# A change to a kernel

A Trainium2 kernel in Tile. Each change is traced through the code before it is run; then its result is given, and at the end why.

## The inputs

From the reference program:

~~~python
D_MODEL = 1024
BATCH = 1
SEQ = 128
DEPTH = 2
DEC_BATCH = 1
DEC_SEQ = 512
PAST_LEN = 128
GRID_W = 64
EPS = 1e-6
MLA_HEADS = 8
MLA_NOPE = 64
MLA_ROPE = 32
MLA_QK = MLA_NOPE + MLA_ROPE
MLA_V = 64
MLA_Q_RANK = 384
MLA_KV_RANK = 256
MLA_WIDTH = MLA_HEADS * MLA_V
ROPE_THETA = 10000.0
ATTN_BLOCK = 128
GDN_HEADS = 4
GDN_DK = 128
GDN_DV = 128
GDN_KW = GDN_HEADS * GDN_DK
GDN_VW = GDN_HEADS * GDN_DV
GDN_CHUNK = 64
CONV_W = 5
CM_GROUPS = 4
CM_CHUNK = 128
CM_WIDTH = 512
CM_GW = CM_WIDTH // CM_GROUPS
N_BRANCH = 3
BRANCH_W = 512
SPLIT_SIZES = (MLA_Q_RANK, MLA_KV_RANK, MLA_ROPE, MLA_WIDTH,
               2 * GDN_KW + GDN_VW, 2 * GDN_HEADS, 2 * GDN_HEADS, GDN_VW,
               CM_WIDTH, CM_WIDTH, CM_WIDTH, N_BRANCH * D_MODEL)
D_IN = sum(SPLIT_SIZES)
kernel_name = "hybrid_mla_gdn_chunkmlp_prefix_diffusion_step"
~~~

The reference program's inputs, by name, type and shape:

~~~text
x_prompt: float32 [1, 128, 1024]
x_sample: float32 [1, 512, 1024]
cache_ckv: float32 [1, 2, 128, 256]
cache_krope: float32 [1, 2, 128, 32]
state_gdn: float32 [1, 2, 2, 4, 128, 128]
c: float32 [1, 1024]
c_ctx: float32 [1024]
norm_g: float32 [2, 1024]
w_mod: float32 [2, 1024, 3072]
b_mod: float32 [2, 3072]
w_in: float32 [2, 1024, 7856]
q_a_norm: float32 [2, 384]
w_uq: float32 [2, 384, 768]
kv_a_norm: float32 [2, 256]
w_ukv: float32 [2, 256, 1024]
q_norm: float32 [2, 96]
k_norm: float32 [2, 96]
conv_w: float32 [2, 5, 1536]
a_log: float32 [2, 2, 4]
dt_bias: float32 [2, 2, 4]
gdn_onorm: float32 [2, 128]
cm_ln_g: float32 [2, 512]
cm_ln_b: float32 [2, 512]
w_s: float32 [2, 4, 128, 128]
b_s: float32 [2, 4, 128]
w_branch: float32 [2, 3, 512, 1024]
w_o: float32 [2, 1024, 1024]
~~~

## The kernel

This version passes the check below. Parts that the changes do not touch are left out, as marked.

~~~python
from contextlib import ExitStack
import concourse.bass as bass
import concourse.tile as tile
from concourse import mybir
from concourse._compat import with_exitstack
F32 = mybir.dt.float32
F32R = mybir.dt.float32r
I32 = mybir.dt.int32
AF = mybir.ActivationFunctionType
ALU = mybir.AluOpType
AX = mybir.AxisListType
PSUM = bass.MemoryType.PSUM
P = 128
NT = 640
NL = 512
HF = 320
KM = 8
DEPTH = 2
NB = {"G": 13, "V": 3, "qkv": 8, "C": 5, "D": 6, "ld": 1, "th": 4, "iv": 7, "Q": 8, "R": 12, "raw": 3, "hi": 3, "lo": 3}
EPS = 1e-6
HP = 100000
QK_SCALE = 96.0 ** -0.5
GELU_C = 0.7978845608028654
GELU_A = 0.044715
B_CQ, B_CKV, B_ZA, B_QKV, B_ZB, B_CU, B_CV, B_ZC, B_GL = 0, 3, 5, 9, 21, 25, 29, 33, 37
BLOCK_COLS = (
    [128 * j for j in range(3)]
    + [384 + 128 * j for j in range(2)]
    + [672 + 128 * j for j in range(4)]
    + [1184 + 128 * j for j in range(12)]
    + [2736 + 128 * j for j in range(4)]
    + [3248 + 128 * j for j in range(4)]
    + [3760 + 128 * j for j in range(4)]
    + [4272 + 128 * j for j in range(4)]
    + [4784 + 128 * j for j in range(24)]
)
class Kern:
    pass
@with_exitstack
def trunk_kernel(ctx: ExitStack, tc: tile.TileContext, a, o, depth=DEPTH, dump=None):
    nc = tc.nc
    V, S, G, PE = nc.vector, nc.scalar, nc.gpsimd, nc.tensor
    const = ctx.enter_context(tc.tile_pool(name="const", bufs=1))
    lay = ctx.enter_context(tc.tile_pool(name="lay", bufs=2))
    sb = ctx.enter_context(tc.tile_pool(name="sb", bufs=2))
    ps = ctx.enter_context(tc.tile_pool(name="ps", bufs=2, space=PSUM))
    uid = [0]
    def T(shape, tag, dt=F32, bufs=None, pool=None):
        uid[0] += 1
        kw = {} if bufs is None else {"bufs": bufs}
        return (pool or sb).tile(shape, dt, tag=tag, name=f"{tag}_{uid[0]}", **kw)
    def pdense():
        return T([P, 512], "dn", pool=ps, bufs=2)
    def pnorm():
        return T([P, 512], "p2", pool=ps, bufs=2)
    def p1():
        return T([P, 512], "mm", pool=ps, bufs=2)
    def p2():
        return T([P, 1024], "p2", pool=ps, bufs=2)
    def X(tag, shape, dt=F32):
        return T(shape, tag, dt, bufs=NB[tag])
    def rsqrt(v, y, w):
        V.tensor_scalar(w.bitcast(I32), v.bitcast(I32), 1, None, ALU.logical_shift_right)
        V.tensor_scalar(y.bitcast(I32), w.bitcast(I32), -1.0, float(0x5F3759DF), ALU.mult, ALU.add)
        for _ in range(3):
            V.tensor_tensor(w, v, y, ALU.mult)
            V.scalar_tensor_tensor(w, w, -0.5, y, ALU.mult, ALU.mult)
            V.scalar_tensor_tensor(y, w, 1.5, y, ALU.add, ALU.mult)
        return y
    def R(shape):
        return X("R", shape)
    def dbg(name, t):
        if dump and name in dump:
            nc.sync.dma_start(dump[name], t)
    def cload(name, shape):
        t = T(shape, "c_" + name, pool=const)
        nc.sync.dma_start(t, a[name])
        return t
    cc = cload("cc", [P, KM, 2])
    sel = cload("sel", [P, 2])
    ident = cload("ident", [P, P])
    dram = ctx.enter_context(tc.tile_pool(name="dram", bufs=1, space=bass.MemoryType.DRAM))
    xt = [None] * KM
    xsrc = [a["xT"][:, k, :] for k in range(KM)]
    masks = T([P, 5, P], "c_masks", pool=const)
    LE, GE, GT, LT, ONE = range(5)
    m01 = T([P, 2], "c_m01", pool=const)
    i16 = T([P, 16], "c_i16", pool=const)
    msk16 = T([P, 2, 32], "c_msk16", pool=const)
    cos = T([P, 6, 32], "c_cos", pool=const)
    sin = T([P, 6, 32], "c_sin", pool=const)
    ropeT = T([P, NT], "c_ropeT", pool=const)
    s32 = T([P, KM, 32], "c_s32", pool=const)
    V.memset(s32, 0.0)
    cth = T([P, KM, 2], "c_cth", pool=const)
    S.activation(cth, cc, AF.Tanh, scale=0.5)
    V.scalar_tensor_tensor(cth, cth, 1.0, cc, ALU.add, ALU.mult)
    V.tensor_scalar(s32[:, :, 0:2], cth, 0.5, None, ALU.mult)
    def wload(src):
        w = X("raw", [P, 512])
        nc.sync.dma_start(w[:, 0 : src.shape[1]], src)
        return w
    def split_w(w, hi, lo):
        S.copy(hi, w)
        V.tensor_tensor(lo, w, hi, ALU.subtract)
    def wsplit(src, m=P):
        n = src.shape[1]
        w, hi, lo = wload(src), X("hi", [P, 512], F32R), X("lo", [P, 512], F32R)
        with tc.high_priority(HP):
            split_w(w[:, 0:n], hi[:, 0:n], lo[:, 0:n])
        return [(hi[:, c : c + m], lo[:, c : c + m]) for c in range(0, n, m)]
    def mm3(out, ah, al, bh, bl, start, stop):
        PE.matmul(out, ah, bh, start=start, stop=False)
        PE.matmul(out, ah, bl, start=False, stop=False)
        PE.matmul(out, al, bh, start=False, stop=stop)
    def dense(wk, xh, xl, evac, m=P):
        for hf in range(2):
            acc = pdense()
            cs = slice(hf * HF, hf * HF + HF)
            for k, (wh, wl) in enumerate(wk):
                mm3(acc[0:m, 0:HF], wh, wl, xh[k][:, cs], xl[k][:, cs], k == 0, k == len(wk) - 1)
            with tc.high_priority(HP):
                evac(acc[0:m, 0:HF], hf * HF, hf * HF + HF)
    class Mod:
        def __init__(self, l):
            self.l = l
            self.bm = T([P, 24], "bmod", pool=lay)
            nc.sync.dma_start(self.bm, a["b_mod"][l])
            self.ng = T([P, KM], "normg", pool=lay)
            nc.sync.dma_start(self.ng, a["norm_g"][l])
            self.raw = T([P, 24, 2], "mod", pool=lay)
            self.todo = []
            self.sc = T([P, KM, 2], "scale", pool=lay)
            self.gate = T([P, KM, 2], "gate", pool=lay)
        def block(self, j, tag, psum=p2):
            acc = psum()
            for hf in range(2):
                w = X(tag, [P, 4, P])
                nc.sync.dma_start(w, a["w_mod"][self.l, j, hf])
                for q in range(4):
                    PE.matmul(acc[32 * q : 32 * q + 32, 0:P], s32[:, 4 * hf + q, :], w[:, q, :], start=(hf == 0), stop=(hf == 1), tile_position=(0, 32 * q))
            rows = T([P, P], "mrow", bufs=2)
            V.tensor_copy(rows, acc[:, 0:P])
            self.todo.append((j, rows))
            if len(self.todo) > 1:
                self.finish()
        def flush(self):
            while self.todo:
                self.finish()
        def finish(self):
            j, rows = self.todo.pop(0)
            pm = p1()
            PE.matmul(pm[:, 0:2], rows, sel, start=True, stop=True)
            m = self.raw[:, j, :]
            V.tensor_scalar(m, pm[:, 0:2], self.bm[:, j : j + 1], None, ALU.add)
            k = j % 8
            if j // 8 == 1:
                V.tensor_scalar(self.sc[:, k, :], m, 1.0, self.ng[:, k : k + 1], ALU.add, ALU.mult)
            if j // 8 == 2:
                V.tensor_scalar(self.gate[:, k, :], m, 0.25, None, ALU.mult)
    STREAMS = ((0, NL, 0), (NL, NT, 1))
    def norm_add(k):
        if k == 0:
            nsum[0] = X("C", [P, NT])
        sq = nsum[0] if k == 0 else X("C", [P, NT])
        S.activation(sq, xt[k], AF.Square)
        if 0 < k < KM - 1:
            V.tensor_tensor(nsum[0], nsum[0], sq, ALU.add)
        return sq
    def norm_end(sq):
# ... lines 171 to 178 left out
        for t in range(5):
            PE.matmul(prs[:, t * P : (t + 1) * P], rstd[:, t : t + 1].broadcast_to([P, P]), ident, start=True, stop=True)
        rs = X("C", [P, NT])
        S.copy(rs, prs[:, 0:NT])
        return rs
    def make_h(rs, md, k):
        n, full = X("qkv", [P, NT]), X("qkv", [P, NT])
        hi = T([P, NT], f"hh{k}", F32R, bufs=1)
        lo = T([P, NT], f"hl{k}", F32R, bufs=1)
        V.tensor_tensor(n, xt[k], rs, ALU.mult)
        for c0, c1, s in STREAMS:
            S.activation(full[:, c0:c1], n[:, c0:c1], AF.Identity, scale=md.sc[:, k, s : s + 1], bias=md.raw[:, k, s : s + 1])
        S.copy(hi, full)
        V.tensor_tensor(lo, full, hi, ALU.subtract)
        return hi, lo
    def tanh2(psrc, tag="th"):
        t = X("th", [P, HF])
        S.activation(t, psrc, AF.Tanh, scale=0.5)
        return t
    def split2(f):
        hi = X("qkv", [P, NT], F32R)
        S.copy(hi, f)
        lo = X("qkv", [P, NT], F32R)
        V.tensor_tensor(lo, f, hi, ALU.subtract)
        return hi, lo
    def scratch():
        uid[0] += 1
        return dram.tile([P, NT], F32, tag=f"sp{uid[0]}", name=f"sp{uid[0]}")
    def spill(t):
        d_ = scratch()
        nc.sync.dma_start(d_, t)
        return d_
    mods = []
    nsum = [None]
    def layer(l, md, hh, hl, fill):
        K = Kern()
        def lvec(name, shape, src=None):
            t = T(shape, "l_" + name, pool=lay)
            nc.sync.dma_start(t, a[name][l] if src is None else src)
            return t
        def win(b, evac):
            dense(wsplit(a["w_in"][l, b, 0]) + wsplit(a["w_in"][l, b, 1]), hh, hl, evac)
# ... lines 221 to 223 left out
        for t in range(5):
            PE.transpose(pt[:, 48 * t : 48 * t + 48], smallT[:, t * P : (t + 1) * P], ident[0:48, 0:48])
        tok = T([P, 5, 48], "tok", bufs=1)
        V.tensor_copy(tok, pt[:, 0:240].rearrange("p (a b) -> p a b", b=48))
# ... lines 228 to 250 left out
        V.tensor_tensor(acc, acc, za, ALU.mult)
        V.tensor_scalar(xa, xa, 0.0, None, ALU.max)
        V.tensor_tensor(acc, acc, xa, ALU.add)
        g = T([P, 5, 8], "g_g", bufs=1)
# ... lines 255 to 263 left out
        E = T([P, 5, 5, 8], "g_E", bufs=1)
# ... lines 265 to 271 left out
        def conv_block(j, outs):
# ... lines 273 to 276 left out
            def evac(acc, c0, c1):
                if c0 == 0:
                    S.copy(buf[:, 2:322], acc)
                else:
                    S.copy(buf[:, 322:514], acc[:, 0:192])
                    S.copy(buf[:, 518:646], acc[:, 192:320])
# ... lines 283 to 285 left out
            for w in range(1, 5):
                V.scalar_tensor_tensor(cv, buf[:, w : w + 644], convw[:, j, w : w + 1], cv, ALU.mult, ALU.add)
            th = X("C", [P, 644])
            S.activation(th, cv, AF.Tanh, scale=0.5)
            V.scalar_tensor_tensor(outs[0], th[:, 0:512], 1.0, cv[:, 0:512], ALU.add, ALU.mult)
            V.scalar_tensor_tensor(outs[1], th[:, 516:644], 1.0, cv[:, 516:644], ALU.add, ALU.mult)
        brB = []
        def qkv_head(h):
            out = []
            for j in (h, 4 + h, 8 + h):
                t = X("qkv", [P, 5, P])
                conv_block(j, (t[:, 0:4, :], t[:, 4, :]))
                out.append(t)
            return out
        def gdn_head(h, qT, kT, vT):
# ... lines 301 to 312 left out
            ssq = T([P, 2, 5], "ssq", bufs=2)
            for w, src in ((0, qT), (1, kT)):
                pk = p2()
                for t in range(5):
                    PE.transpose(pk[:, t * P : (t + 1) * P], src[:, t, :], ident)
                for t in range(5):
                    S.activation(junk, pk[:, t * P : (t + 1) * P], AF.Square, accum_out=ssq[:, w, t : t + 1])
# ... lines 320 to 335 left out
            for t in range(5):
                PE.transpose(pv[:, t * P : (t + 1) * P], vT[:, t, :], ident)
            vt = X("G", [P, 5, P])
            V.tensor_tensor(vt, pv[:, 0:640].rearrange("p (a b) -> p a b", b=P), ir.unsqueeze(2).broadcast_to([P, 5, P]), ALU.mult)
# ... lines 340 to 342 left out
            for t in range(5):
                PE.matmul(pgq[:, t * P : (t + 1) * P], kT[:, t, :], qT[:, t, :], start=True, stop=True)
            for t in range(5):
                PE.matmul(pgk[:, t * P : (t + 1) * P], kT[:, t, :], kT[:, t, :], start=True, stop=True)
            V.tensor_tensor(at[1], v5(pgq), Bc, ALU.mult)
            V.tensor_tensor(Bc, v5(pgk), Bc, ALU.mult)
# ... lines 349 to 351 left out
            Y = inverse(Bc, br2)
# ... lines 353 to 360 left out
            for d in range(2):
                s0 = T([P, P], "Q", bufs=NB["Q"])
                nc.sync.dma_start(s0, a["state"][l, d, h])
                st.append(s0)
            zdone = [0] * 5
            def vnew(d, t, rp):
                pvn = p1()
                PE.matmul(pvn[:, 0:P], Y[d][:, t, :], rp, start=True, stop=True)
                vs = None
                if t != (3, 0)[d]:
                    vs = X("Q", [P, P])
                    S.activation(vs, pvn[:, 0:P], AF.Copy, scale=res[:, d, t : t + 1])
                S.activation(vn[d][:, t, :], pvn[:, 0:P], AF.Copy, scale=br2[:, d, t : t + 1])
                return vs
            def att_out(t, acc_z):
                po = p1()
                PE.matmul(po[:, 0:P], at[0][:, t, :], vn[0][:, t, :], start=True, stop=False)
                PE.matmul(po[:, 0:P], at[1][:, t, :], vn[1][:, t, :], start=False, stop=True)
                if acc_z:
                    V.tensor_tensor(z[:, t, :], po[:, 0:P], z[:, t, :], ALU.add)
                else:
                    V.tensor_copy(z[:, t, :], po[:, 0:P])
            for d in range(2):
                vs = vnew(d, 4, vt[:, 4, :])
                pc = p1()
                PE.matmul(pc[:, 0:P], kt_[:, 4, :], vs, start=True, stop=True)
                sc_ = T([P, P], "Q", bufs=NB["Q"])
                S.copy(sc_, pc[:, 0:P])
                nc.sync.dma_start(o["new_state"][l, d, h], sc_)
            att_out(4, False)
            for step in range(4):
                for d in range(2):
                    t = step if d == 0 else 3 - step
                    col = 4 * d + h
                    pks = p1()
                    PE.matmul(pks[:, 0:P], kT[:, t, :], st[d], start=True, stop=True)
                    PE.matmul(pks[:, P : 2 * P], qT[:, t, :], st[d], start=True, stop=True)
                    rp = T([P, P], "Q", bufs=NB["Q"])
                    V.scalar_tensor_tensor(rp, pks[:, 0:P], nE[:, d, t, col : col + 1], vt[:, t, :], ALU.mult, ALU.add)
                    if zdone[t] == 0:
                        S.activation(z[:, t, :], pks[:, P : 2 * P], AF.Copy, scale=E[:, d, t, col : col + 1])
                    else:
                        V.scalar_tensor_tensor(z[:, t, :], pks[:, P : 2 * P], E[:, d, t, col : col + 1], z[:, t, :], ALU.mult, ALU.add)
                    vs = vnew(d, t, rp)
                    if step < 3:
                        pkv = p1()
                        PE.matmul(pkv[:, 0:P], kt_[:, t, :], vs, start=True, stop=True)
                        sn = T([P, P], "Q", bufs=NB["Q"])
                        V.scalar_tensor_tensor(sn, st[d], E[:, 4, t, col : col + 1], pkv[:, 0:P], ALU.mult, ALU.add)
                        st[d] = sn
# ... lines 411 to 413 left out
            ssz = T([P, 5], "ssz", bufs=2)
            junk = T([P, P], "Q", bufs=NB["Q"])
            for t in range(5):
                S.activation(junk, z[:, t, :], AF.Square, accum_out=ssz[:, t : t + 1])
# ... lines 418 to 429 left out
            for t0, t1 in ((0, 4), (4, 5)):
                n = (t1 - t0) * P
                pz = p1()
                for t in range(t0, t1):
                    PE.transpose(pz[:, (t - t0) * P : (t - t0 + 1) * P], z[:, t, :], ident)
                S.activation(z[:, t0:t1, :].rearrange("p a b -> p (a b)"), pz[:, 0:n], AF.Copy, scale=onorm[:, 0:1])
            brB.append(spill(z.rearrange("p a b -> p (a b)")))
        def inverse(B, br2):
            u4 = lambda t_: t_.rearrange("p (d a) b -> p d a b", d=2)
            Br = X("iv", [P, 5, 32])
            for q in range(4):
                qs = slice(32 * q, 32 * q + 32)
                S.copy(Br[qs], B[qs, :, qs])
            B32 = X("iv", [P, 10, 32])
            V.tensor_tensor(u4(B32), Br.unsqueeze(1).broadcast_to([P, 2, 5, 32]), br2.unsqueeze(3).broadcast_to([P, 2, 5, 32]), ALU.mult)
            Bd = X("iv", [P, 10, 16])
            V.tensor_scalar(Bd, B32[:, :, 0:16], m01[:, 0:1], None, ALU.mult)
            V.scalar_tensor_tensor(Bd, B32[:, :, 16:32], m01[:, 1:2], Bd, ALU.mult, ALU.add)
            MIR = [16 * (j // 16) + 15 - j % 16 for j in range(32)]
            B16 = X("iv", [P, 5, 16])
            V.stream_shuffle(B16, Bd[:, 5:10, 15::-1], MIR)
            V.tensor_copy(Bd[:, 5:10], B16)
            Y16 = X("iv", [P, 10, 16])
            S.copy(Y16, i16.unsqueeze(1).broadcast_to([P, 10, 16]))
            for s in range(15):
                n = 15 - s
                sh = X("iv", [P, 10, 16])
                V.stream_shuffle(sh[:, :, 0:n], Bd[:, :, s + 1 : 16], [16 * (j // 16) + s for j in range(32)])
                V.tensor_tensor(sh[:, :, 0:n], sh[:, :, 0:n], Y16[:, :, s : s + 1].broadcast_to([P, 10, n]), ALU.mult)
                V.tensor_tensor(Y16[:, :, s + 1 : 16], Y16[:, :, s + 1 : 16], sh[:, :, 0:n], ALU.subtract)
            Ym = X("iv", [P, 5, 16])
            V.stream_shuffle(Ym, Y16[:, 5:10, 15::-1], MIR)
            Ya = X("iv", [P, 10, 32])
            for c in range(2):
                cs = slice(16 * c, 16 * c + 16)
                S.activation(Ya[:, 0:5, cs], Y16[:, 0:5], AF.Copy, scale=m01[:, c : c + 1])
                S.activation(Ya[:, 5:10, cs], Ym, AF.Copy, scale=m01[:, c : c + 1])
            YaT = X("iv", [P, 10, 32])
            V.transpose(YaT, Ya)
            Bm = X("iv", [P, 10, 32])
            V.tensor_tensor(u4(Bm), u4(B32), msk16.unsqueeze(2).broadcast_to([P, 2, 5, 32]), ALU.mult)
            pa = p2()
            for u in range(10):
                for q in range(4):
                    qs = slice(32 * q, 32 * q + 32)
                    PE.matmul(pa[qs, 32 * u : 32 * u + 32], Bm[qs, u, :], YaT[qs, u, :], start=True, stop=True, tile_position=(32 * q, 32 * q))
            t1 = X("iv", [P, 10, 32])
            S.copy(t1, pa[:, 0:320].rearrange("p (a b) -> p a b", b=32))
            pb = p2()
            for u in range(10):
                for q in range(4):
                    qs = slice(32 * q, 32 * q + 32)
                    PE.matmul(pb[qs, 32 * u : 32 * u + 32], t1[qs, u, :], Ya[qs, u, :], start=True, stop=True, tile_position=(32 * q, 32 * q))
            Y2 = X("iv", [P, 10, 32])
            V.tensor_tensor(Y2, Ya, pb[:, 0:320].rearrange("p (a b) -> p a b", b=32), ALU.subtract)
            Y2T = X("iv", [P, 10, 32])
            V.transpose(Y2T, Y2)
            V.tensor_tensor(u4(Y2T), u4(Y2T), br2.unsqueeze(3).broadcast_to([P, 2, 5, 32]), ALU.mult)
            Y = [X("G", [P, 5, P]), X("G", [P, 5, P])]
            for d in range(2):
                G.memset(Y[d], 0.0)
            YT = X("iv", [P, 5, 64])
            G.memset(YT, 0.0)
            for q in range(4):
                qs = slice(32 * q, 32 * q + 32)
                S.copy(Y[0][qs, :, qs], Y2[qs, 0:5])
                S.copy(Y[1][qs, :, qs], Y2[qs, 5:10])
                d = 0 if q < 2 else 1
                c = 32 * (q % 2)
                S.copy(YT[qs, :, c : c + 32], Y2T[qs, 5 * d : 5 * d + 5, :])
            pc = p2()
            for t in range(5):
                for b in range(2):
                    a0, a1 = 64 * b, 64 * b + 32
                    s0, s1 = slice(a0, a0 + 32), slice(a1, a1 + 32)
                    cs = slice(32 * t, 32 * t + 32)
                    PE.matmul(pc[s1, cs], B[s0, t, s1], Y2T[s0, t, :], start=True, stop=True, tile_position=(a0, a1))
                    PE.matmul(pc[s0, cs], B[s1, t, s0], Y2T[s1, 5 + t, :], start=True, stop=True, tile_position=(a1, a0))
            t2 = X("iv", [P, 5, 32])
            S.copy(t2, pc[:, 0:160].rearrange("p (a b) -> p a b", b=32))
            pd = p2()
            for t in range(5):
# ... lines 512 to 531 left out
            for t in range(5):
                cs = slice(64 * t, 64 * t + 64)
                PE.matmul(pf[up_, cs], B[lo_, t, up_], YT[lo_, t, :], start=True, stop=True, tile_position=(0, 64))
                PE.matmul(pf[lo_, cs], B[up_, t, lo_], YT[up_, t, :], start=True, stop=True, tile_position=(64, 0))
            t3 = X("iv", [P, 5, 64])
            S.copy(t3, pf[:, 0:320].rearrange("p (a b) -> p a b", b=64))
            pg_ = p2()
# ... lines 539 to 545 left out
        def silu_block(b, tag):
            zt = X(tag, [P, NT])
            def evac(acc, c0, c1):
                th = tanh2(acc)
                V.scalar_tensor_tensor(zt[:, c0:c1], th, 1.0, acc, ALU.add, ALU.mult)
            win(b, evac)
            return zt
        def gelu_block(b, tag):
            gt_ = T([P, NT], tag, bufs=1)
            def evac(acc, c0, c1):
                q_ = X("th", [P, HF])
                S.activation(q_, acc, AF.Square)
                V.scalar_tensor_tensor(q_, q_, 1.0 / GELU_A, acc, ALU.add, ALU.mult)
                S.activation(q_, q_, AF.Tanh, scale=GELU_C * GELU_A)
                V.scalar_tensor_tensor(gt_[:, c0:c1], q_, 1.0, acc, ALU.add, ALU.mult)
            win(b, evac)
            return gt_
# ... lines 563 to 575 left out
        with tc.high_priority(HP):
            vnt = []
            mv = T([P, 5, 2], "mv", bufs=1)
            for t in range(5):
                pt = pdense()
                for q in range(4):
                    PE.transpose(pt[:, q * P : (q + 1) * P], gv[q][:, t * P : (t + 1) * P], ident)
                st6 = T([P, 6], "st6", bufs=2)
                V.bn_stats(st6, pt)
# ... lines 585 to 614 left out
        for q in range(4):
            zc = silu_block(B_ZC + q, "D")
            V.tensor_tensor(cu[q], cu[q], zc, ALU.mult)
            for t0, t1 in ((0, 4), (4, 5)):
                n, cs = t1 - t0, slice(t0 * P, t1 * P)
                psv = pdense()
                for t in range(t0, t1):
                    PE.matmul(psv[:, (t - t0) * P : (t - t0 + 1) * P], vnt[t][:, q * P : (q + 1) * P], wsT[:, q, :], start=True, stop=True)
                sv = X("ld", [P, 4, P])
                V.scalar_tensor_tensor(sv[:, 0:n, :], psv[:, 0 : n * P].rearrange("p (a b) -> p a b", b=P), lngh[:, q : q + 1],
                                       b2[:, q, :].unsqueeze(1).broadcast_to([P, n, P]), ALU.mult, ALU.add)
# ... lines 626 to 631 left out
        def mod_fill():
            left[0] -= 1
            for _ in range(-(-len(fill) // (left[0] + 1))):
                u, j = fill.pop(0)
                if u != l:
                    md.flush()
                mods[u].block(j, "G")
        def branch(n, brs):
            bh, bl = [], []
            for q, f in enumerate(brs):
                if n == 0:
                    mod_fill()
                if n < 2:
                    u = X("ld", [P, NT])
                    nc.sync.dma_start(u, f)
                    f = silu_block((B_ZA, B_ZB)[n] + q, "C")
                    V.tensor_tensor(f, f, u, ALU.mult)
                hi, lo = split2(f)
                bh.append(hi)
                bl.append(lo)
            for m in range(KM):
                if n == 0:
                    mod_fill()
                ga = {}
                def ev1(acc, c0, c1):
                    ga[c0] = X("th", [P, HF])
                    S.activation(ga[c0], acc, AF.Tanh, scale=0.5)
                win(B_GL + 8 * n + m, ev1)
                first = len(yacc) <= m
                if first:
                    yacc.append(T([P, NT], f"ya{m}", bufs=1))
                y = yacc[m]
                def ev2(acc, c0, c1):
                    if first:
                        V.scalar_tensor_tensor(y[:, c0:c1], ga[c0], 1.0, acc, ALU.add, ALU.mult)
                    else:
                        V.scalar_tensor_tensor(ga[c0], ga[c0], 1.0, acc, ALU.add, ALU.mult)
                        V.tensor_tensor(y[:, c0:c1], y[:, c0:c1], ga[c0], ALU.add)
# ... lines 670 to 685 left out
        def lowrank(b0, n, norm, tag):
            his, los, sqs = [], [], []
            for j in range(n):
                hi = X("D" if n == 3 else "C", [P, NT], F32R)
                lo = X("D" if n == 3 else "C", [P, NT], F32R)
                sq = X("qkv", [P, NT])
                his.append(hi)
                los.append(lo)
                sqs.append(sq)
                def evac(acc, c0, c1):
                    S.activation(hi[:, c0:c1], acc, AF.Copy, scale=norm[:, j : j + 1])
                    V.scalar_tensor_tensor(lo[:, c0:c1], acc, norm[:, j : j + 1], hi[:, c0:c1], ALU.mult, ALU.subtract)
                    S.activation(sq[:, c0:c1], acc, AF.Square)
                    if tag == "ckv" and c0:
                        S.copy(ckvc[:, j, :], acc[:, 192:320])
# ... lines 701 to 706 left out
            return his, los, pss
        ckvc = T([P, 2, P], "iv", bufs=NB["iv"])
        cqh, cql, pss = lowrank(B_CQ, 3, qa, "cq")
        rqv = R([P, 5])
# ... lines 711 to 716 left out
        rkv = T([P, 6], "rkv", bufs=1)
# ... lines 718 to 724 left out
        pt = p1()
        cks = T([P, 2, P], "iv", bufs=NB["iv"])
        for j in range(2):
            V.tensor_scalar(cks[:, j, :], ckvc[:, j, :], kva[:, j : j + 1], None, ALU.mult)
            PE.transpose(pt[:, j * P : (j + 1) * P], cks[:, j, :], ident)
        nck = T([P, 256], "iv", bufs=NB["iv"])
        V.tensor_scalar(nck, pt[:, 0:256], rkv[:, 4:5], None, ALU.mult)
        nc.sync.dma_start(o["new_ckv"][l], nck)
        cch = T([P, 2, P], "iv", bufs=NB["iv"])
        nc.sync.dma_start(cch, a["cache_ckvT"][l])
        cchh = T([P, 2, P], "iv", F32R, bufs=NB["iv"])
        cchl = T([P, 2, P], "iv", F32R, bufs=NB["iv"])
        for j in range(2):
            S.copy(cchh[:, j, :], cch[:, j, :])
# ... lines 739 to 742 left out
        ksq = T([P, 6, 32], "ksq", bufs=1)
        V.tensor_tensor(ksq, krt, krt, ALU.mult)
        ssr = T([P, 6], "ssr", bufs=1)
        V.tensor_reduce(ssr, ksq, AX.X, ALU.add)
        V.tensor_scalar(ssr, ssr, 1.0 / 96, EPS, ALU.mult, ALU.add)
        krot = T([P, 6, 32], "krot", bufs=1)
        kv4 = krt.rearrange("p t (a b c) -> p (t a) b c", a=2, b=2)
        ko4 = ksq.rearrange("p t (a b c) -> p (t a) b c", a=2, b=2)
        V.tensor_tensor(krot, krt, kcos, ALU.mult)
        s4 = ksin.rearrange("p t (a b c) -> p (t a) b c", a=2, b=2)
        V.tensor_tensor(ko4[:, :, 0, :], kv4[:, :, 1, :], s4[:, :, 0, :], ALU.mult)
        V.tensor_tensor(ko4[:, :, 1, :], kv4[:, :, 0, :], s4[:, :, 1, :], ALU.mult)
        V.tensor_tensor(krot, krot, ksq, ALU.add)
        brA = []
        def awsplit(src, n):
            w, hi, lo = X("G", [P, 576]), X("G", [P, 576], F32R), X("G", [P, 576], F32R)
            nc.sync.dma_start(w[:, 0:n], src)
            split_w(w[:, 0:n], hi[:, 0:n], lo[:, 0:n])
            return hi, lo
        class Pair:
            pass
        h2 = lambda p_: p_.rearrange("p (a b) -> p a b", b=512)[:, :, 0:HF]
        n2 = lambda t_: t_.rearrange("p (a b) -> p a b", b=HF)
        def prep(hp, pr):
            pr.qT = []
            ss = R([P, 2, 5])
            for j in range(2):
                wuh, wul = awsplit(a["w_uq"][l, 2 * hp + j], 384)
                pq = p2()
                for hf in range(2):
                    cs = slice(hf * HF, hf * HF + HF)
                    for k in range(3):
                        ks = slice(k * P, (k + 1) * P)
                        mm3(pq[:, 512 * hf : 512 * hf + HF], wuh[:, ks], wul[:, ks], cqh[k][:, cs], cql[k][:, cs], k == 0, k == 2)
                qf, qh, ql = X("G", [P, NT]), X("G", [P, NT], F32R), X("G", [P, NT], F32R)
                V.scalar_tensor_tensor(n2(qf), h2(pq), qcol[:, 0:1], n2(ropeT), ALU.mult, ALU.mult)
                sq = X("G", [96, NT])
                S.activation(n2(sq), h2(pq)[0:96], AF.Square)
                pss = p1()
                for t in range(5):
                    PE.matmul(pss[:, t : t + 1], sq[:, t * P : (t + 1) * P], ones1[0:96], start=True, stop=True)
                V.tensor_tensor(ss[:, j, :], pss[:, 0:5], rq2, ALU.mult)
                S.copy(qh, qf)
                V.tensor_tensor(ql, qf, qh, ALU.subtract)
                pr.qT.append((qh, ql))
                if j == 0:
                    yield
            V.tensor_scalar(ss, ss, EPS, None, ALU.add)
            rr = rsqrt(ss, R([P, 2, 5]), R([P, 2, 5]))
            pr.scl = T([P, 2, 5], "scl", bufs=2)
            V.scalar_tensor_tensor(pr.scl, rr, QK_SCALE, rq.unsqueeze(1).broadcast_to([P, 2, 5]), ALU.mult, ALU.mult)
            yield
            wkh, wkl = awsplit(a["w_ukv"][l, hp], 512)
            pr.Vt = X("G", [P, 5, 2, 64])
            pr.Vc = X("Q", [P, 2, 64])
            kn = [X("G", [P, 5, P]), X("G", [P, 5, P])]
            knc = X("iv", [P, 2, P])
            for u in range(3):
                pk = p1()
                for t in (2 * u, 2 * u + 1):
                    cs = slice(t * P, (t + 1) * P)
                    o_ = 256 * (t % 2)
                    for j in range(2):
                        js = slice(j * 256, (j + 1) * 256)
                        xh, xl = (ckh[j][:, cs], ckl[j][:, cs]) if t < 5 else (cchh[:, j, :], cchl[:, j, :])
                        mm3(pk[:, o_ : o_ + 256], xh, xl, wkh[:, js], wkl[:, js], j == 0, j == 1)
                p4 = pk.rearrange("p (t h c) -> p t h c", t=2, h=2)
                m = 2 if u < 2 else 1
                ts = slice(2 * u, 2 * u + m)
                for j in range(2):
                    S.copy(kn[j][:, ts, 0:64], p4[:, 0:m, j, 0:64])
                V.tensor_tensor(pr.Vt[:, ts], p4[:, 0:m, :, 64:128], rkv[:, ts].unsqueeze(2).unsqueeze(3).broadcast_to([P, m, 2, 64]), ALU.mult)
                if u == 2:
                    S.copy(knc[:, :, 0:64], p4[:, 1, :, 0:64])
                    S.copy(pr.Vc, p4[:, 1, :, 64:128])
            yield
            ss = R([P, 2, 6])
            for j in range(2):
                sq = X("G", [P, 6, 64])
                S.activation(sq[:, 0:5], kn[j][:, :, 0:64], AF.Square)
                S.activation(sq[:, 5], knc[:, j, 0:64], AF.Square)
                V.tensor_reduce(ss[:, j, :], sq, AX.X, ALU.add)
            bc26 = lambda v: v.unsqueeze(1).broadcast_to([P, 2, 6])
            V.tensor_tensor(ss, ss, bc26(rkv2), ALU.mult)
            V.tensor_tensor(ss, ss, bc26(ssr), ALU.add)
            rr = rsqrt(ss, R([P, 2, 6]), R([P, 2, 6]))
            rn = R([P, 2, 6])
            V.tensor_tensor(rn, rr, bc26(rkv), ALU.mult)
            V.tensor_tensor(knc[:, :, 0:64], knc[:, :, 0:64], rn[:, :, 5:6].broadcast_to([P, 2, 64]), ALU.mult)
            for e in range(2):
                es = slice(64 + 32 * e, 96 + 32 * e)
                V.tensor_tensor(knc[:, :, es], krot[:, 5:6, :].broadcast_to([P, 2, 32]), rr[:, :, 5:6].broadcast_to([P, 2, 32]), ALU.mult)
            pr.kT = []
            kch, kcl = X("iv", [P, 2, P], F32R), X("iv", [P, 2, P], F32R)
            pr.kTc = [(kch[:, j, :], kcl[:, j, :]) for j in range(2)]
            for j in range(2):
                V.tensor_tensor(kn[j][:, :, 0:64], kn[j][:, :, 0:64], rn[:, j, 0:5].unsqueeze(2).broadcast_to([P, 5, 64]), ALU.mult)
                V.tensor_tensor(kn[j][:, :, 64:128].rearrange("p t (e c) -> p t e c", e=2), krot[:, 0:5, :].unsqueeze(2).broadcast_to([P, 5, 2, 32]),
                                rr[:, j, 0:5].unsqueeze(2).unsqueeze(3).broadcast_to([P, 5, 2, 32]), ALU.mult)
                ptk = p2()
                for t in range(5):
                    PE.transpose(ptk[:, t * P : (t + 1) * P], kn[j][:, t, :], ident)
                PE.transpose(ptk[:, 640:768], knc[:, j, :], ident)
                kh, kl = X("G", [P, NT], F32R), X("G", [P, NT], F32R)
                for h_, l_, p_ in ((kh, kl, ptk[:, 0:640]), (kch[:, j, :], kcl[:, j, :], ptk[:, 640:768])):
                    S.copy(h_, p_)
                    V.tensor_tensor(l_, p_, h_, ALU.subtract)
                pr.kT.append((kh, kl))
            yield
        def softmax(src, n, pr, j, t, out):
            mx = T([P, 1], "mx1", bufs=3)
            V.tensor_reduce(mx, src, AX.X, ALU.max)
            sc_ = pr.scl[:, j, t : t + 1]
            V.scalar_tensor_tensor(mx, mx, -1.0, sc_, ALU.mult, ALU.mult)
            ls = T([P, 1], "ls1", bufs=3)
            S.activation(out, src, AF.Exp, scale=sc_, bias=mx[:, 0:1], accum_out=ls[:, 0:1])
            V.reciprocal(ls, ls)
            V.tensor_scalar(out, out, ls[:, 0:1], None, ALU.mult)
        def latent_tile(pr, qt):
            qs = slice(qt * P, (qt + 1) * P)
            PT = []
            for j in range(2):
                psS = p2()
                for u, (a_, b_) in enumerate(((0, 0), (0, 1), (1, 0))):
                    w = pr.qT[j][a_][:, qs]
                    PE.matmul(psS[:, 0:512], w, pr.kT[j][b_][:, 0:512], start=(u == 0), stop=(u == 2))
                    PE.matmul(psS[:, 512:640], w, pr.kTc[j][b_], start=(u == 0), stop=(u == 2))
                pp = X("V", [P, NT])
                softmax(psS[:, 0:640], NT, pr, j, qt, pp)
                pst = p2()
                for kt in range(5):
                    PE.transpose(pst[:, kt * P : (kt + 1) * P], pp[:, kt * P : (kt + 1) * P], ident)
                pT = X("V", [P, 5, P])
                S.copy(pT.rearrange("p a b -> p (a b)"), pst[:, 0:640])
                PT.append(pT)
            po = p1()
            for kt in range(5):
                for e in range(2):
                    es = slice(64 * e, 64 * e + 64)
                    PE.matmul(po[es, 0:P], pr.Vt[:, kt, e, :] if kt < 4 else pr.Vc[:, e, :], PT[e][:, kt, :],
                              start=(kt == 0), stop=(kt == 4), tile_position=(0, 64 * e))
            oa = X("Q", [P, P])
            S.copy(oa, po[:, 0:P])
            nc.sync.dma_start(pr.oa[:, qs], oa)
        def context_tile(pr):
            psc = p1()
            for j in range(2):
                qc, kc = ([v[:, NL:NT] for v in w] for w in (pr.qT[j], pr.kT[j]))
                mm3(psc[:, j * P : (j + 1) * P], qc[0], qc[1], kc[0], kc[1], True, True)
            pc = X("iv", [P, 2, P])
            for j in range(2):
                softmax(psc[:, j * P : (j + 1) * P], P, pr, j, 4, pc[:, j, :])
            ptc = p1()
            for j in range(2):
                PE.transpose(ptc[:, j * P : (j + 1) * P], pc[:, j, :], ident)
            pcT = X("iv", [P, 2, P])
            S.copy(pcT, ptc[:, 0:256].rearrange("p (h c) -> p h c", h=2))
            po = p1()
            for e in range(2):
                es = slice(64 * e, 64 * e + 64)
                PE.matmul(po[es, 0:128], pr.Vt[:, 4, e, :], pcT[:, e, :], start=True, stop=True, tile_position=(0, 64 * e))
            oa = X("Q", [P, P])
            S.copy(oa, po[:, 0:P])
            nc.sync.dma_start(pr.oa[:, NL:NT], oa)
        pairs = [Pair() for _ in range(4)]
        for _ in prep(0, pairs[0]):
            pass
        for hp in range(4):
            pr = pairs[hp]
            pr.oa = scratch()
            nxt = prep(hp + 1, pairs[hp + 1]) if hp < 3 else iter(())
            for qt in range(4):
                latent_tile(pr, qt)
                if qt == 1:
                    context_tile(pr)
                next(nxt, None)
            brA.append(pr.oa)
        branch(2, brC)
        branch(1, brB)
        branch(0, brA)
        for md_ in mods:
            md_.flush()
        yh, yl = [], []
        for k in range(KM):
            hi_ = T([P, NT], f"hh{k}", F32R, bufs=1)
            S.copy(hi_, yacc[k])
            lo_ = T([P, NT], f"hl{k}", F32R, bufs=1)
            V.tensor_tensor(lo_, yacc[k], hi_, ALU.subtract)
            yh.append(hi_)
            yl.append(lo_)
        last = l == depth - 1
        for m in range(KM):
            wk = wsplit(a["w_o"][l, m, 0]) + wsplit(a["w_o"][l, m, 1])
            xo = X("ld", [P, NT])
            nc.sync.dma_start(xo, xsrc[m])
            xn = T([P, NT], f"ya{m}", bufs=1)
            def evac(acc, c0, c1):
                cuts = ((0, c1, 0),) if c0 == 0 else ((c0, NL, 0), (NL, c1, 1))
                for b0, b1, s in cuts:
                    V.scalar_tensor_tensor(xn[:, b0:b1], acc[:, b0 - c0 : b1 - c0], md.gate[:, m, s : s + 1], xo[:, b0:b1], ALU.mult, ALU.add)
            dense(wk, yh, yl, evac)
            if last:
                nc.sync.dma_start(o["y"][:, m, :], xn)
            else:
                xt[m] = xn
                xsrc[m] = spill(xn)
                sq = norm_add(m)
        return None if last else sq
    for k in range(KM):
        xt[k] = T([P, NT], f"ya{k}", bufs=1)
        nc.sync.dma_start(xt[k], a["xT"][:, k, :])
    for name, t in (("masks", masks), ("m01", m01), ("i16", i16), ("msk16", msk16), ("cos", cos), ("sin", sin), ("ropeT", ropeT)):
        nc.sync.dma_start(t, a[name])
    mods.extend(Mod(l) for l in range(depth))
    for k in range(KM):
        sq = norm_add(k)
    rs = norm_end(sq)
    hs = []
    for k in range(KM):
        mods[0].block(k, "G")
        mods[0].block(8 + k, "G", pdense)
        if k:
            hs.append(make_h(rs, mods[0], k - 1))
    mods[0].flush()
    hs.append(make_h(rs, mods[0], KM - 1))
    for l in range(depth):
        fill = [] if l else [(0, j) for j in range(16, 24)]
        if l + 1 < depth:
            fill += [(l + 1, j) for j in range(16)]
        sq = layer(l, mods[l], [h[0] for h in hs], [h[1] for h in hs], fill)
        if l + 1 < depth:
            rs = norm_end(sq)
            for j in range(16, 24):
                mods[l + 1].block(j, "G")
            mods[l + 1].flush()
            hs = [make_h(rs, mods[l + 1], k) for k in range(KM)]
def shape_constants(np):
    p = np.arange(128)
    f = lambda x: np.ascontiguousarray(x, dtype=np.float32)
    le = p[:, None] <= p[None, :]
    masks = np.stack([le, le.T, ~le, ~le.T, np.ones((128, 128), bool)], 1)
    masks[:, 2] = p[:, None] > p[None, :]
    masks[:, 3] = p[:, None] < p[None, :]
    low = (p % 32) < 16
    m01 = np.stack([low, ~low], 1)
    i16 = (p[:, None] % 16) == np.arange(16)[None, :]
    c32 = np.arange(32)
    msk16 = np.stack([low[:, None] & (c32 >= 16)[None, :], (~low)[:, None] & (c32 < 16)[None, :]], 1)
    sel = (p[:, None] % 32) == np.arange(2)[None, :]
    inv = np.float32(10000.0) ** (-np.arange(8, dtype=np.float32) / np.float32(8))
    tok = np.arange(512)
    ang = np.stack([(tok // 64).astype(np.float32)[:, None] * inv, (tok % 64).astype(np.float32)[:, None] * inv], 1)
# ... lines 995 to 999 left out
    sin = np.concatenate([sin, np.zeros((2, 128, 32))], 0).transpose(1, 0, 2)
    return {"ident": f(np.eye(128)), "masks": f(masks), "m01": f(m01), "i16": f(i16), "msk16": f(msk16),
            "sel": f(sel), "cos": f(cos), "sin": f(sin), "ropeT": f(ropeT)}
def lay_out(np, x):
    f = np.ascontiguousarray
    L = DEPTH
    A = {k: np.asarray(v) for k, v in x.items()}
# ... lines 1007 to 1014 left out
    cols = np.concatenate([np.arange(s, s + 128) for s in BLOCK_COLS])
    d["w_in"] = f(w[:, :, cols].reshape(L, 2, 4, 128, len(BLOCK_COLS), 128).transpose(0, 4, 1, 3, 2, 5)).reshape(L, len(BLOCK_COLS), 2, 128, 512)
    small = np.concatenate([w[:, :, 640:672], w[:, :, 2720:2736]], 2)
    d["w_small"] = f(small.reshape(L, 8, 128, 48).transpose(0, 2, 1, 3)).reshape(L, 128, 384)
# ... lines 1019 to 1041 left out
OUTS = {"y": (128, 8, 640), "new_ckv": (2, 128, 256), "new_krope": (2, 128, 32), "new_state": (2, 2, 4, 128, 128)}
def kernel(**inputs):
# ... lines 1044 to 1048 left out
    a = {k: nc.dram_tensor(f"in_{k}", v.shape, mybir.dt.from_np(v.dtype), kind="ExternalInput").ap() for k, v in arrays.items()}
    o = {k: nc.dram_tensor(f"out_{k}", s, F32, kind="ExternalOutput").ap() for k, s in OUTS.items()}
# ... lines 1051 to 1062 left out
~~~

## The check

Each version is built for the chip and then run in the instruction-level simulator with its race detector on. The run must end, and the outputs must be finite and agree with the reference within bounds. A version can fail by a data race, a semaphore race, a deadlock, NaN or inf, wrong values, a read of memory that it has not written, or a refusal by the build. The simulator fills memory that was never written with NaN and refuses most reads of bytes that still belong to an earlier tile. Tile gives a tile its slot at its first write; tiles of one tag take their slots in the order in which the code first writes them, while other ready work may be reordered; a deadlock over slots is found when the kernel is built.

## Change 1, to the kernel above

~~~diff
--- before.py
+++ after.py
@@ -16,7 +16,7 @@
 HF = 320
 KM = 8
 DEPTH = 2
-NB = {"G": 13, "V": 3, "qkv": 8, "C": 5, "D": 6, "ld": 1, "th": 4, "iv": 7, "Q": 8, "R": 12, "raw": 3, "hi": 3, "lo": 3}
+NB = {'G': 12, 'V': 4, 'qkv': 8, 'C': 5, 'D': 6, 'ld': 1, 'th': 4, 'iv': 7, 'Q': 8, 'R': 12, 'raw': 3, 'hi': 3, 'lo': 3}
 EPS = 1e-6
 HP = 100000
 QK_SCALE = 96.0 ** -0.5
~~~

### Trace

1. The diff has one hunk, the `NB` line. `"G"` goes from 13 to 12 slots and `"V"` from 3 to 4. The other entries keep their values, and quotes and key order have no effect. `NB` is read through `X(tag, ...)`, so pool `sb` is touched at tags G and V. No shape, index, bank or instruction changes.

2. Space. The largest printed G tile is `[P, 5, P]` or `[P, NT]` in F32, 640 × 4 = 2560 bytes per partition. V holds `pp` `[P, NT]` and `pT` `[P, 5, P]`, also 2560 bytes. One slot lost and one gained leaves the printed sum level. Nothing grows.

3. V tag. `latent_tile` writes `pp`, then `pT`, for j = 0 and 1. Both `pT` tiles are held until `po`, but the second `pp` is released before its own `pT` is written, so the peak in one query tile is 2. Four slots cover that, so the V half only adds room.

4. G tiles held by a finished pair. `prep` leaves `pr.qT` with `(qh, ql)` for two heads, 4 tiles; `pr.kT` with `(kh, kl)` for two heads, 4 tiles; and `pr.Vt`, 1 tile. `pr.kTc` is on tag iv and `pr.Vc` on Q. The pair holds 9 G slots. In code order `latent_tile(pr, 3)` still reads all nine, apart from parts it does not index.

5. First trip, hp = 0, after qt = 0: `next(nxt, None)` runs `prep(1)` for j = 0. `awsplit` writes w (10), hi (11), lo (12). That fits 12. After the split w is free, and after the `mm3` calls hi and lo are free, leaving 9. Then `qf` is written (10), `sq` (11), `qh` (12). `sq` is released once the `pss` matmuls end, so `ql` takes the twelfth. Does this segment stall? No: each release depends only on work already startable. On leaving, `qf` is gone and `qh`, `ql` stay, giving 11 held.

6. Second trip, after qt = 1 and `context_tile`: `prep(1)` for j = 1 calls `awsplit` again. The DMA writes w into slot 12. `split_w` does `S.copy(hi, w)`, which needs a thirteenth slot while w is still its source. Under the new count there is none.

7. Could one of the 12 holders be released by reordered work? The holders are w, the pair-1 `qh`, `ql`, and pair 0's nine. w is released only after `hi` and `lo` are written. Pair 1's tiles are read only by pair 1's later latent and context tiles. `pr.Vt` and the eight q and k tiles need qt = 2 and qt = 3.

8. Can qt = 2 run ahead of the stalled segment? Its first step is `psS = p2()` and `PE.matmul(psS[:, 0:512], ...)`, on PSUM tag p2. In code order the p2 tile before it is `pq = p2()` of `prep(1)`, j = 1. Its first write is `PE.matmul(out, ah, bh)` with ah = `wuh`, the blocked `hi`. Tiles of one tag are first written in code order, so `psS` of qt = 2 stands behind `pq`, and qt = 3 behind that. The cycle is: `hi` needs a G slot, the slot needs a qt = 3 read, that needs `psS`, which needs `pq`, which needs `hi`.

9. The code-order count reaches 14 with `lo`, above the passing version's 13, so this disagreement must be resolved. With 13, `hi` takes the last slot and the first `pq` matmul can be written without `lo`. `pq` then holds one of two p2 slots, and `psS` and `pst` of qt = 2 pass through the other. `psS` of qt = 3, j = 0 follows; no p2 tile lies in the intervening K segment. V at 3 suffices: two `pT` plus one `pp`. That `psS` finishes the last reads of head 0's `qT` and `kT`, freeing four G slots for `lo`. With 12 this escape is shut, because `hi` itself has no place.

10. Does the extra V slot open another way? `psS` must come before any `pp`, and `psS` is blocked at tag p2. The V slot is never reached.

11. Other G users: `gdn_head` and `inverse` are partly left out, so their exact peak under 12 is not formed. The attention cycle uses only printed lines.

12. Weighing. No data, address or ordering fault appears. The G cycle occurs at hp = 0, qt = 1 in the first layer, follows from slot counts and tag order on every schedule, and should be found while the kernel is built. The forecast is a slot deadlock.

Verdict before the run: it deadlocks (chance of passing: 4 in 100).

### Result

The version deadlocked.

~~~text
DeadlockException: Deadlock detected!
Tile rkv_3279_16560 (needed by I-16561, InstMemset from kernel.py::718) is waiting for a slot of tag 'rkv' of pool 'sb' (bufs=1); all of that tag's slots are held by rkv_1084_5352.
Tile G_1195_5816 (needed by I-5819, InstTensorCopy from kernel.py::104) is waiting for a slot of tag 'G' of pool 'sb' (bufs=12); all of that tag's slots are held by G_1104_5428, G_1105_5429, G_1113_5468, G_1114_5469, G_1123_5504, G_1140_5599, G_1141_5600, G_1143_5614, G_1144_5615, G_1166_5708, G_1167_5709, G_1194_5815.
Tile C_1900_9467 (needed by I-9507, InstTensorScalarPtr from kernel.py::550) is waiting for a slot of tag 'C' of pool 'sb' (bufs=5); all of that tag's slots are held by C_1061_5201, C_1062_5202, C_1072_5273, C_1073_5274, C_1876_9353.
Tile dn_1931_9594 (needed by I-9595, InstMatmult from kernel.py::113) is waiting for a slot of tag 'dn' of pool 'ps' (bufs=2); all of that tag's slots are held by dn_1907_9480, dn_1909_9508.
Tile hi_1953_9704 (needed by I-9706, InstTensorCopy from kernel.py::104) is waiting for a slot of tag 'hi' of pool 'sb' (bufs=3); all of that tag's slots are held by hi_1926_9584, hi_1929_9590, hi_1950_9698.
Tile raw_1981_9872 (needed by I-9873, InstDMACopy from kernel.py::101) is waiting for a slot of tag 'raw' of pool 'sb' (bufs=3); all of that tag's slots are held by raw_1952_9702, raw_1971_9806, raw_1974_9812.
If the tiles on a line above must be live at the same time, raise bufs= for their tag or give some of them another tag.
  line 1051, in kernel: with tile.TileContext(nc) as tc:
~~~

## Trying a fix

Steps 6 to 8 found it: the G line of the message, bufs=12, lists twelve holders, `G_1194_5815` being `w`, while `G_1195_5816` is `hi`, first written by I-5819 at line 104. The repair must take `w` off G, using V's added slot.

~~~diff
--- before.py
+++ after.py
@@ -756,5 +756,5 @@
         brA = []
         def awsplit(src, n):
-            w, hi, lo = X("G", [P, 576]), X("G", [P, 576], F32R), X("G", [P, 576], F32R)
+            w, hi, lo = X("V", [P, 576]), X("G", [P, 576], F32R), X("G", [P, 576], F32R)
             nc.sync.dma_start(w[:, 0:n], src)
             split_w(w[:, 0:n], hi[:, 0:n], lo[:, 0:n])
~~~

`hi` becomes G's twelfth tile, so `pq` can start; V's four slots cover `w` and the `pp` and `pT` tiles of qt = 2. The `psS` of qt = 3, j = 0 then frees four G slots for `lo`. Later `kn[1]` may wait for qt = 3, j = 1, whose p2 path stays open. A V tile of 2304 bytes fits the 2560-byte slot. Left-out V users and the tight V count are the remaining risk, judged small. Chance of passing: 88 in 100.

The patched version passed the check.

The pass confirms that G at 12 and V at 4 build once `w` is on V; the patched version was not run on a chip. The patch cures the fault for the check. "The repair must take `w` off G" is too strong: the kernel at the top passes with `w` on G and 13 slots. What is given up: while `w` is held, its V slot is not extra room for `pp` and `pT`. Which schedule freed a slot for `lo` is not shown.

## Why change 1 failed

The rule that decides the case comes from the statement of the check: a tile gets its slot at its first write, and tiles of one tag are first written in code order, so a blocked `pq` also holds back the later `psS`. Before the change, a thirteenth G slot let `hi` be written and `pq` begin. The other lines of the message are likely later work queued behind this.

On a chip. The build stops while the instructions are being ordered, so no program exists and nothing reaches a chip.

The trace in hindsight. The forecast of a slot deadlock was right. Steps 6 to 8 decided it, and they hold. Step 9's account of why 13 slots pass agrees with the tag orders and with the pass at 13, although no run shows that schedule itself. Step 11 left the G peak of `gdn_head` and `inverse` open because lines are left out. The patched version passed with 12 G slots, so those users fit that count in the build, though their exact peak stays unknown. The extra V slot did not help by itself, as step 10 said; in the patched version it makes room for `w`.

To carry over. When a tag's `bufs` is cut, count its live tiles at each first write, across every piece of work that the code interleaves, and check whether the work that would free one stands behind the blocked tile in another tag's order.
